# A change to a kernel

A Trainium2 kernel in raw Bass. Each change is traced through the code before it is run; then its result is given, and at the end why.

## The inputs

From the reference program:

~~~python
D_MODEL = 1024
BATCH = 1
SEQ = 256
DEPTH = 2
HEAD_DIM = 64
Q_BLOCK = 128
NSA_HEADS = 8
NSA_KV_HEADS = 2
CMP_LEN = 32
CMP_STRIDE = 16
CMP_HIDDEN = 256
SLC_LEN = 64
SLC_TOPN = 16
NSA_WINDOW = 512
FORCE_SCORE = 1e4
SB_HEADS = 4
SWA_HEADS = 4
SWA_KV_HEADS = 2
SWA_WINDOW = 128
NUM_BUCKETS = 32
MAX_DISTANCE = 128
N_BIAS_HEADS = NSA_HEADS + SWA_HEADS
D_FF = 2816
NORM_EPS = 1e-6
NEG_INF = -1e30
N_BRANCHES = 3
SPLIT_SIZES = (
    NSA_HEADS * HEAD_DIM,
    NSA_KV_HEADS * HEAD_DIM, NSA_KV_HEADS * HEAD_DIM,
    NSA_KV_HEADS * HEAD_DIM, NSA_KV_HEADS * HEAD_DIM,
    NSA_KV_HEADS * HEAD_DIM, NSA_KV_HEADS * HEAD_DIM,
    3 * NSA_HEADS,
    SB_HEADS * HEAD_DIM, SB_HEADS * HEAD_DIM, SB_HEADS * HEAD_DIM,
    SWA_HEADS * HEAD_DIM, SWA_KV_HEADS * HEAD_DIM, SWA_KV_HEADS * HEAD_DIM,
    N_BRANCHES * D_MODEL,
)
D_IN = sum(SPLIT_SIZES)
SPLIT_POINTS = tuple(int(p) for p in np.cumsum(SPLIT_SIZES)[:-1])
GRID_W = 64
CTX_LEN = 256
EPS = 1e-6
def setup_inputs(seed=0):
    out = dict(first_inputs(seed))
    for name, value in second_inputs(seed + 1).items():
        if name != "x":
            out[name + "_2"] = value
    return out
def setup_inputs(seed=0):
    import zlib
    import numpy as np
    out = dict(_drawn_inputs(seed))
    spreads = {}
    factors = {'ffn1_norm': 3.906,
     'mix_norm': 3.49,
     'nsa_q_norm': 8.0,
     'nsa_k_norm': 8.0,
     'swa_q_norm': 8.0,
     'swa_k_norm': 8.0,
     'swa_sinks': 62.592,
     'ffn2_norm': 4.733,
     'norm_mix_g_2': 4.305,
     'norm_mlp_g_2': 25.041,
     'hy_conv_b_2': 4.547,
     'attn_sink_2': 8.0,
     'final_g_2': 20.576,
     'ret_log_rate_2': 27.712,
     'od_w_in_2': 8.0,
     'od_w_out_2': 8.0}
    for name, (base, spread) in spreads.items():
        noise = np.random.default_rng([zlib.crc32(name.encode()), seed]).standard_normal(out[name].shape)
        drawn = base * np.exp(spread * noise) if base else spread * noise
        out[name] = jnp.asarray(drawn.astype(out[name].dtype))
    for name, factor in factors.items():
        out[name] = (out[name] * factor).astype(out[name].dtype)
    return out
~~~

## The kernel

This version passes the check below. Parts that the changes do not touch are left out, as marked.

~~~python
import concourse.bass as bass
from concourse import mybir
from contextlib import ExitStack
import numpy as np
F32 = mybir.dt.float32
F32R = mybir.dt.float32r
ALU = mybir.AluOpType
ACT = mybir.ActivationFunctionType
AX = mybir.AxisListType
NEG = -1e30
EPS = 1e-6
def table_onehot():
# ... lines 13 to 83 left out
ADA_AT = {(s, step): u for u, (s, step) in enumerate((s, step) for s in ("a0", "b0", "a1", "b1") for step in ADA[s])}
def turns():
    out = {}
    for (s, step), u in ADA_AT.items():
# ... lines 88 to 104 left out
        self.table[key] = token
    def at(self, *key):
        if not self.counted:
            return self.table.get(key)
        return self.table[key]
class Line:
    def __init__(self, marks, sem):
        self.marks, self.sem, self.n, self.seen = marks, sem, 0, {}
    def done(self, *keys):
        self.n += 1
        for key in keys:
            self.marks.put(key, (self.sem, self.n))
        return self.sem, 1
    def here(self, *key):
        self.marks.put(key, (self.sem, self.n))
    def last(self):
        return (self.sem, self.n)
    def new(self, *tokens):
        out = []
        for token in tokens:
            if token is not None and self.seen.get(token[0].name, 0) < token[1]:
                self.seen[token[0].name] = token[1]
                out.append(token)
        return out
class Landing:
    def __init__(self, marks, sem):
        self.marks, self.sem, self.n = marks, sem, 0
    def done(self, *keys):
        self.n += 16
        for key in keys:
            self.marks.put(key, (self.sem, self.n))
        return self.sem, 16
class Blank:
    def __getattr__(self, name):
        return self.op
    def op(self, *a, **k):
        return self
    def then_inc(self, *a):
        return self
class Ring:
    def __init__(self, banks):
        self.banks, self.turn, self.held, self.place = banks, 0, {}, {}
    def take(self, key):
        i = self.turn % 7
        self.turn += 1
        was, self.held[i] = self.held.get(i), key
        self.place[key] = i
        return self.banks[i], was
    def restart(self):
        self.turn, self.held = 0, {}
class Box:
    pass
class Map:
    def __init__(self, nc, ctx, t):
        self.t = t
        self.plain, self.rounded = [], []
        for i, n in enumerate((LOW, HIGH)):
            at = (nc.sbuf_base + 31) // 32 * 32
            self.plain.append(ctx.enter_context(nc.sbuf_tensor(f"plain{i}", [128, n], F32)))
# ... lines 164 to 169 stand in the diff
        self.lay()
        self.units, self.U, self.ada_of = [], {}, {}
        self.plan()
        self.split_units = [m for m, u in enumerate(self.units) if u[2] == "split"]
        self.split_turn = {m: n for n, m in enumerate(self.split_units)}
    def piece(self, tensors, o, n):
        return tensors[0][:, o:o + n] if o < LOW else tensors[1][:, o - LOW:o - LOW + n]
    def words(self, o, n):
        return self.piece(self.plain, o, n)
    def split_words(self, o, n):
        return self.piece(self.rounded, o, n)
    def seen(self, o, n):
        return self.split_words(o, n).bitcast(F32)
    def take(self, n):
        a = self.words(self.top, n)
        self.top += n
        assert self.top <= LOW + HIGH, self.top
        return a
    def take_split(self, n):
        o = self.top
        self.take(2 * n)
        return self.seen(o, n), self.split_words(o, n), self.split_words(o + n, n)
    def bank(self, *key):
        return self.banks[self.ring.place.get(key, 0)]
    def hx(self, k, lo, hi):
        return self.HSr[:, 0, k, lo:hi], self.HSr[:, 1, k, lo:hi]
    def part(self, m, k, c0, n=128):
        o = self.slot(m) + k * self.units[m][3] + c0
        return self.split_words(o, n), self.split_words(o + 2048, n)
    def raw(self, m):
        return self.words(RAW + 2048 * (m % AHEAD), self.units[m][1])
    def halves(self, m):
        width, raw, o = self.units[m][1], self.raw(m), self.slot(m)
        for a, n in ((0, width // 2), (width // 2, width - width // 2)):
            yield raw[:, a:a + n], self.split_words(o + a, n), self.seen(o + a, n), self.split_words(o + 2048 + a, n)
    def slot(self, m):
        return SPLIT + 4096 * (self.split_turn[m] % AHEAD)
    def before(self, m):
        n = self.split_turn[m] - AHEAD
        return self.split_units[n] if n >= 0 else None
    def is_split(self, m):
        return m < len(self.units) and self.units[m][2] == "split"
    def col(self, name, i=0, n=1):
        j = self.place[name] + i
        return self.cols[:, j:j + n]
    def scratch(self, n):
        b = Box()
        b.rstd = self.take(n)
        b.sq = [self.take(n), self.take(n)]
        b.tmp = [self.take(n), self.take(n)]
        b.four = b.tmp + b.sq
        b.acc = b.tmp[0]
        return b
    def lay(self):
        take, take_split = self.take, self.take_split
        self.base = take(769)
        self.ident, self.blk64 = self.base[:, 0:128], self.base[:, 128:256]
        self.strict, self.valid0 = self.base[:, 256:384], self.base[:, 384:385]
        self.sbmask = self.base[:, 385:769]
        self.ones, self.ones1024, self.ones512 = take(128), take(128), take(128)
        self.cols = take(360)
        self.sinks, self.asinks, self.lrate = take(8), take(8), take(8)
        self.epsc, self.onec, self.spare, self.nsinks, self.nasinks = take(1), take(1), take(1), take(8), take(8)
        self.relx = take(12)
# ... lines 234 to 238 left out
        self.cc = grid(take(16), c=8)
# ... lines 240 to 246 left out
        self.onehot = take(1024)
        self.rrow = [take(512) for _ in range(4)]
# ... lines 249 to 254 left out
        at = 0
# ... lines 256 to 269 left out
        at = 68
# ... lines 271 to 419 left out
    def unit(self, key, parts, width, kind="split", cols=256):
        self.U[key] = len(self.units)
        self.units.append((parts, width, kind, cols))
    def gather(self, key, k, *parts, kind="split"):
        cols = sum(p[1] for p in parts)
        lots, at = [], 0
        for src, n in parts:
            lots.append((0, 128, 0, k * cols, k, at, n, src.rearrange("(k p) n -> p k n", p=128)))
            at += n
        self.unit(key, lots, k * cols, kind, cols)
    def square(self, key, w, k0, k, c0, n, kind="split"):
# ... lines 431 to 477 left out
        self.gather((s, "nk"), 8, (w[:, 768:896], 128), (w[:, 1024:1152], 128))
        w1(0, 0)
        self.paired((s, "wq"), w, 2072, 2, 0, 2)
        w1(0, 1)
        self.square((s, "wk"), w, 0, 8, 2328, 128)
        values(0)
        w1(1, 0)
        values(1)
        for blk in range(12):
            if blk == 1:
                w1(1, 1)
            self.square((s, "bg", blk), w, 0, 8, 2584 + blk * 256, 256)
        un, ub, us = t["w_up_nsa"][l], t["w_up_sb"][l], t["w_up_swa"][l]
        for blk in range(4):
            cs = slice(blk * 256, blk * 256 + 256)
            parts = [(0, 128, 1024, 512, 2, 0, 256, ub[:, cs].rearrange("(k p) n -> p k n", p=128))]
            for g in range(2):
                p = (g * 64, g * 64 + 64)
                parts.append((*p, 0, 1024, 4, 0, 256, un[g * 256:g * 256 + 256, cs].rearrange("(k p) n -> p k n", p=64)))
                parts.append((*p, 1536, 512, 2, 0, 256, us[g * 128:g * 128 + 128, cs].rearrange("(k p) n -> p k n", p=64)))
            self.unit((s, "wu", blk), parts, 2048)
        for blk in range(4):
            self.square((s, "wo", blk), t["w_out"][l], 0, 8, blk * 256, 256)
    def plan_even(self):
        w, wo = self.t["ev_w_in_2"][0], self.t["ev_w_out_2"][0]
        for jj in range(2):
            self.paired(("e", "q", jj), w, 1536, 4, 2 * jj, 2)
        self.square(("e", "kv"), w, 0, 8, 2048, 256)
        for part, blk in ((1, 0), (2, 0), (1, 1), (2, 1), (0, 0), (0, 1)):
            self.square(("e", "cv", part, blk), w, 0, 8, part * 512 + blk * 256, 256)
        for blk in range(4):
            cs = slice(blk * 256, blk * 256 + 256)
            parts = [(0, 128, 0, 1024, 4, 0, 256, wo[0:512, cs].rearrange("(k p) n -> p k n", p=128))]
            for g in range(2):
                parts.append((g * 64, g * 64 + 64, 1024, 1024, 4, 0, 256,
                              wo[512 + g * 256:768 + g * 256, cs].rearrange("(k p) n -> p k n", p=64)))
            self.unit(("e", "wo", blk), parts, 2048)
    def plan_mlp(self, l):
        s, b = f"p{l}", self.mlp[l]
        for half in range(b.seqs):
            for blk in range(b.part // 2):
                self.square((s, "w1", half, blk), self.t["mlp_w1_2"][l], 0, 8, (half * b.part + blk * 2) * 128, 256)
            for blk in range(4):
                for k0 in range(0, b.part, 8):
                    self.square((s, "w2", half, blk, k0), self.t["mlp_w2_2"][l], half * b.part + k0, 8, blk * 256, 256)
    def plan_odd(self):
        w, wo = self.t["od_w_in_2"][0], self.t["od_w_out_2"][0]
        for h in range(4):
            self.square(("o", "k", h), w, 0, 8, 1024 + h * 256, 256)
            self.square(("o", "q", h), w, 0, 8, h * 256, 256)
            for half in range(2):
                self.square(("o", "v", h, half), w, 0, 8, 2048 + h * 512 + half * 256, 256)
            for d in range(2):
                for half in range(2):
                    self.square(("o", "g", h, d, half), w, 0, 8, 4096 + d * 2048 + h * 512 + half * 256, 256)
        for blk in range(4):
            for k0 in range(0, 16, 8):
                self.square(("o", "wo", blk, k0), wo, k0, 8, blk * 256, 256)
HN = {("q", 0): 0, ("q", 1): 1, "nk": 0, ("q", 2): 1, "wk": 0, "kc": 1}
# ... lines 537 to 542 stand in the diff
def tensor_program(pe, L, M):
    at, new, done, here, U = M.marks.at, L.new, L.done, L.here, M.U
    hx, part = M.hx, M.part
    ident, ones1024 = M.ident, M.ones1024
    def bank(*key):
        b, was = M.ring.take(key)
        if was is not None:
            for s in new(at("free", *was)):
                pe.wait_ge(*s)
        return b
    def ready(m):
        if M.units[m][2] == "raw":
            for s in new(at("raw", m)):
                pe.wait_ge(*s)
        else:
            for s in new(at("lo", m, 1)):
                pe.wait_ge(*s)
    def product(dst, pairs, first=True, last=True):
        n = len(pairs)
        for i, (a, b) in enumerate(pairs):
            pe.matmul(dst, a[0], b[0], start=first and i == 0, stop=False)
            pe.matmul(dst, a[0], b[1], start=False, stop=False)
            ins = pe.matmul(dst, a[1], b[0], start=False, stop=last and i == n - 1)
        return ins
    def plain(dst, pairs, first=True, last=True):
        n = len(pairs)
        for i, (a, b) in enumerate(pairs):
            ins = pe.matmul(dst, a, b, start=first and i == 0, stop=last and i == n - 1)
        return ins
    def turn(steps):
        for o, i in steps:
            ins = pe.transpose(o, i, ident[0:i.shape[0], 0:i.shape[0]])
        return ins
    def stage(was):
        for s in new(at("end", was, "act"), at("end", was, "dve"), at("end", was, "pool")):
            pe.wait_ge(*s)
    def flush(s, lo=0, hi=256, acc=None, sq=None):
        b = M.banks[7][:, lo:hi]
        for x in new(at(s, "acc", 6)):
            pe.wait_ge(*x)
        pe.matmul(b, ones1024, acc, start=True, stop=False)
        for x in new(at(s, "sq", 7)):
            pe.wait_ge(*x)
        pe.matmul(b, ones1024, sq, start=False, stop=True).then_inc(*done((s, "stat")))
    def spread(s, q, acc, sq, *ready_):
        b = M.banks[7]
        for x in new(*ready_):
            pe.wait_ge(*x)
        for tile in range(2):
            o, ts = b[:, 256 * q + tile:256 * q + tile + 1], slice(128 * tile, 128 * tile + 128)
            pe.matmul(o, acc[:, ts], ones1024[:, 0:1], start=True, stop=False)
            ins = pe.matmul(o, sq[:, ts], ones1024[:, 0:1], start=False, stop=True)
        ins.then_inc(*done((s, "stat", q)))
    def spread_two(s, q):
        cs = slice(256 * q, 256 * q + 256)
        spread(s, q, M.two.acc[:, cs], M.two.sq[1][:, cs], at(s, "acc", 6, q), at(s, "sq", 7, q))
    def broadcast(s, q):
        b = bank(s, "rstd", q)
        for x in new(at(s, "rcol", q)):
            pe.wait_ge(*x)
        for tile in range(2):
            ins = pe.matmul(b[:, 128 * tile:128 * tile + 128], M.rcol[:, 2 * q + tile:2 * q + tile + 1].to_broadcast([128, 128]), ident,
                            start=True, stop=True)
        ins.then_inc(*done((s, "rstd", q)))
    def opening(s, m, bs, sums, spreads):
        for q in (1, 0):
            cs = slice(256 * q, 256 * q + 256)
            for k in range(8):
                if q and k == 2:
                    sums()
                if q and k == 5:
                    spreads()
                for x in new(at("h", s, k, q)):
                    pe.wait_ge(*x)
                for j in range(2):
                    ins = product(bs[j][:, cs], [(part(m, k, j * 128), hx(k, cs.start, cs.stop))], k == 0, k == 7)
        return ins
    def flush_one(s):
        flush(s, 0, 256, M.one.acc, M.one.sq[1])
    def setup():
        for s in new(at("base")):
            pe.wait_ge(*s)
        for tile in range(2):
            for g in range(2):
                b = bank("in", tile, g)
                for s in new(at("x", tile)):
                    pe.wait_ge(*s)
                turn([(b[:, j * 128:j * 128 + 128], M.xin[:, tile, (4 * g + j) * 128:(4 * g + j + 1) * 128])
                      for j in range(4)]).then_inc(*done(("in", tile, g)))
        columns(0)
        here("end", "x", "pe")
    def columns(r):
        b = bank("cols", r)
        for s in new(at("rows", r)):
            pe.wait_ge(*s)
        turn([(b[:, 0:M.nrows[r]], M.R[r][0:M.nrows[r], :])]).then_inc(*done(("cols", r)))
    def prepare(step):
        if step == 0:
# ... lines 641 to 653 stand in the diff
            for s in new(at("fma", n, v, 7)):
                pe.wait_ge(*s)
            turn([(b[:, j * 128:j * 128 + 128], M.acc(n, v)[:, (4 * half + j) * 128:(4 * half + j + 1) * 128])
                  for j in range(4)]).then_inc(*done(("ada", n, v, half)))
    def context(step):
        if 3 <= step < 7:
            tile, g = divmod(step - 3, 2)
            b = bank("ctx", tile, g)
            for s in new(at("ctx")):
                pe.wait_ge(*s)
            turn([(b[:, j * 128:j * 128 + 128], M.cin[:, tile, (4 * g + j) * 128:(4 * g + j + 1) * 128])
                  for j in range(4)]).then_inc(*done(("ctx", tile, g)))
        elif step == 22:
            spread("c", 1, M.ctx_acc, M.ctx_sq[1], at("c", "acc", 6), at("c", "sq", 7))
        elif step == 24:
            broadcast("c", 1)
    def fill(s, step):
        if s == "a0" and step < 4:
            prepare(step)
        elif s == "b1":
            context(step)
        if (s, step) in TURNS:
            modulation(*TURNS[s, step])
    def ffn(s, was, l):
        f = M.ffn
        for blk in range(11):
            m = U[s, "g", blk]
            bs = [bank(s, "gu", blk, j) for j in range(2)]
            if blk == 0:
                for k in range(8):
                    for x in new(at("lo", m, k // 4), at("h", s, k)):
                        pe.wait_ge(*x)
                    for j in range(2):
                        ins = product(bs[j][:, 0:256], [(part(m, k, j * 128), hx(k, 0, 256))], k == 0, k == 7)
                ins.then_inc(*done(("unit", m)))
                if was == "x":
                    broadcast(was, 0)
                else:
                    flush_one(was)
            else:
                ready(m)
                for j in range(2):
                    ins = product(bs[j][:, 0:256], [(part(m, k, j * 128), hx(k, 0, 256)) for k in range(8)])
                ins.then_inc(*done(("unit", m)))
            fill(s, 2 * blk)
            m = U[s, "u", blk]
            ready(m)
            for j in range(2):
                keys = [("unit", m)] if j else []
                product(bs[j][:, 256:512], [(part(m, k, j * 128), hx(k, 0, 256)) for k in range(8)]).then_inc(
                    *done((s, "gu", blk, j), *keys))
            fill(s, 2 * blk + 1)
        for x in range(12):
            blk, k0 = x // 3, 8 * (x % 3)
            m = U[s, "d", blk, k0]
            if k0 == 0:
                bs = [bank(s, "d", 2 * blk + j) for j in range(2)]
            ready(m)
            for j in range(2):
# ... lines 713 to 723 left out
    def mixer(s, was, l):
        b_, a_ = M.mix, M.mix.att
        for x in new(*[at("flat", i) for i in range(8, 12)]):
            pe.wait_ge(*x)
        def project(m, js, b):
            ready(m)
            for x, j in enumerate(js):
# ... lines 731 to 755 left out
        def keyfactors():
            for x in new(at(s, "rq")):
                pe.wait_ge(*x)
            for name, n in (("nk", 4), ("wk", 2)):
                b = bank(s, name, "r")
                for c in range(n):
                    for g in range(2):
                        f = MS[name] + 2 * c + g
                        ins = pe.matmul(b[g * 64:g * 64 + 64, c * 128:c * 128 + 128], b_.rq[:, f:f + 1].to_broadcast([128, 64]),
# ... lines 765 to 799 left out
        for x in range(2):
            for k in range(8):
# ... lines 802 to 805 left out
                for e, m in enumerate((m0, m1)):
# ... lines 807 to 836 left out
        for half in range(2):
# ... lines 838 to 942 left out
        def third(x):
# ... lines 944 to 950 left out
            if kind == "n":
                for g, p in enumerate(ps):
                    pe.matmul(b[p, 0:128], b_.vc[0:15, g, :], b_.pct[0:15, 4 * g + j, i, :], start=True, stop=False)
            for r in range(2):
                for kt in range(mt):
                    c = r * mt + kt
                    for g, p in enumerate(ps):
# ... lines 958 to 1017 left out
    def even(was):
# ... lines 1019 to 1142 left out
        def spectrum(q):
            for kc in range(2):
                for a, mat in enumerate((b_.cm, b_.sm)):
# ... lines 1146 to 1234 left out
        for half in range(b_.seqs):
# ... lines 1236 to 1308 left out
    def odd(was):
# ... lines 1310 to 1322 left out
        for h in range(4):
# ... lines 1324 to 1350 left out
            for d in range(2):
# ... lines 1352 to 1366 left out
                for c2 in range(2):
# ... lines 1368 to 1370 left out
                    for e in range(2):
# ... lines 1372 to 1375 left out
                        for x, jt in enumerate(full):
# ... lines 1377 to 1436 left out
def scalar_program(act, L, M):
    at, new, done, here, U = M.marks.at, L.new, L.done, L.here, M.U
# ... lines 1439 to 1444 left out
        act.activation(top, raw, ACT.Copy, scale=1.0).then_inc(*done(("hi", m, half)))
# ... lines 1446 to 1471 left out
            act.activation(o, t, ACT.Copy, scale=1.0).then_inc(*done(("hx", s, c, q)))
    def square_part(s, c, q):
        cs = slice(256 * q, 256 * q + 256)
        for x in new(at(s, "x", c, q), at(s, "acc", c - 2)):
            act.wait_ge(*x)
        act.activation(M.two.sq[c % 2][:, cs], X[:, c, cs], ACT.Square, bias=0.0, scale=1.0).then_inc(*done((s, "sq", c, q)))
    def turn(s, was, shift):
        square_part(was, 6, 1)
        square_part(was, 7, 1)
        columnroot(was, 1)
        square_part(was, 6, 0)
        for i in range(16):
            if i == 3:
                square_part(was, 7, 0)
            if i == 5:
                columnroot(was, 0)
            opened(s, i, *((1, i) if i < 8 else (0, i - 8)), shift)
    def square(s, c, token, lo=0, hi_=256, sq=None):
        free = at(s, "acc", c - 2) if c >= 2 else None
        for x in new(token, free):
            act.wait_ge(*x)
        act.activation(sq[c % 2][:, 0:hi_ - lo], X[:, c, lo:hi_], ACT.Square, bias=0.0, scale=1.0).then_inc(*done((s, "sq", c)))
        if c == 1:
            act.activation(M.spare, M.epsc, ACT.Sqrt, bias=0.0, scale=1.0).then_inc(*done())
    def weighted(s, c, token, name, l):
        for x in new(token):
            act.wait_ge(*x)
        act.activation(HSr[:, 0, c, 0:256], X[:, c, 0:256], ACT.Copy, scale=col(f"{name}_norm", l * 8 + c)).then_inc(
            *done(("hx", s, c)))
    def early(s, c, token, l):
        for x in new(token):
            act.wait_ge(*x)
        act.activation(HSr[:, 0, c, 256:512], X[:, c, 0:256], ACT.Copy, scale=col("mix_norm", l * 8 + c)).then_inc(
            *done(("earlyhi", s, c)))
    def setup():
        for dst, src in M.rows[0]:
            act.dma_start(dst, src).then_inc(*M.land("rows0").done(("rows", 0)))
        for tile in range(2):
            for s in new(at("x", tile)):
                act.wait_ge(*s)
            act.activation(M.xsq[tile], M.xin[:, tile, :], ACT.Square, bias=0.0, scale=1.0 / 32,
                           accum_out=M.rcol[:, tile:tile + 1]).then_inc(*done(("mean", tile)))
        hi_half(0, 0)
        for c in range(2):
            weighted("a0", c, at("colsv", 0), "ffn1", 0)
        hi_half(0, 1)
        for c in range(2, 8):
            weighted("a0", c, at("colsv", 0), "ffn1", 0)
        for s in new(at("set", "epsc"), at("mean", 1)):
            act.wait_ge(*s)
        act.activation(M.rcol[:, 0:2], M.rcol[:, 0:2], ACT.Sqrt, bias=M.epsc, scale=1.0).then_inc(*done(("x", "root", 0)))
        here("end", "x", "act")
    def prepare(step):
        if step == 0:
            for s in new(at("small")):
                act.wait_ge(*s)
            act.activation(M.lrate, M.lrate, ACT.Exp, bias=0.0, scale=1.0).then_inc(*done(("lrate",)))
            for s in new(at("colsv", 2)):
                act.wait_ge(*s)
# ... lines 1531 to 1545 stand in the diff
            if g == 1:
                b = M.bank("ctx", tile, g)
                for s in new(at("ctx", tile, g)):
                    act.wait_ge(*s)
                act.activation(X[:, 4:8, 256 + tile * 128:384 + tile * 128], grid(b[:, :], c=4), ACT.Copy, scale=1.0).then_inc(
                    *done(("ctxin", tile, g), ("free", "ctx", tile, g)))
        elif 7 <= step < 15:
            for s in new(at("ctxin", 1, 0), at("ctxin", 1, 1)):
                act.wait_ge(*s)
            square("c", step - 7, None, 256, 512, M.ctx_sq)
        elif step == 23:
            columnroot("c", 1)
        elif step == 24:
            for s in new(at("c", "rstd", 1)):
                act.wait_ge(*s)
            act.activation(M.crstd, M.bank("c", "rstd", 1)[:, 0:256], ACT.Copy, scale=1.0).then_inc(
                *done(("crstd",), ("free", "c", "rstd", 1)))
        elif 25 <= step < 33:
            c = step - 25
            for s in new(at("ctmp", c), at("h", "e", c - 2, 1) if c >= 2 else None):
                act.wait_ge(*s)
            act.activation(M.cfull[c % 2], M.ctmp[c % 2], ACT.Identity, bias=M.MODS[0][:, c, 1:2],
                           scale=M.GM[0][:, c, 1:2]).then_inc(*done(("cfull", c)))
            for s in new(at("cfull", c)):
                act.wait_ge(*s)
            act.activation(HSr[:, 0, c, 256:512], M.cfull[c % 2], ACT.Copy, scale=1.0).then_inc(*done(("hx", "e", c, 1)))
    def fill(s, step):
        if s == "a0" and step < 4:
            prepare(step)
        elif s == "b1":
            context(step)
        if (s, step) in ADA_AT:
            hi(U["ada", ADA_AT[s, step]] + 3)
    def ffn(s, was, l):
        f = M.ffn
        stage(was)
        if s == "a0":
            hi(U[s, "g", 0] + 1)
        hi(U[s, "g", 0] + 2)
        for blk in range(11):
            if blk == 0 and s != "a0":
                root(was, M.one.rstd)
            hi(U[s, "g", blk] + 3)
            fill(s, 2 * blk)
            early_next = s != "a0" and blk < 10
            if early_next:
                hi(U[s, "u", blk] + 3)
                fill(s, 2 * blk + 1)
            for j in range(2):
                c = 2 * blk + j
                for x in new(at(s, "g", c)):
                    act.wait_ge(*x)
                act.activation(f.sg[:, c % 4, :], f.sg[:, c % 4, :], ACT.Silu, bias=0.0, scale=1.0).then_inc(*done((s, "silu", c)))
            for j in range(2):
                c = 2 * blk + j
                for x in new(at(s, "gu", c)):
                    act.wait_ge(*x)
                act.activation(f.hr[:, c, :], f.sg[:, c % 4, :], ACT.Copy, scale=1.0).then_inc(*done((s, "hidhi", c)))
            if not early_next:
# ... lines 1605 to 1641 left out
    def mixer(s, was, l):
        b_, a_ = M.mix, M.mix.att
        stage(was)
        for x in new(*[at("flat", i) for i in range(8, 12)]):
# ... lines 1646 to 1652 left out
        def headsq(name, src, n, free=None):
# ... lines 1654 to 1754 left out
        act.activation(M.spare, M.epsc, ACT.Exp, bias=0.0, scale=1.0).then_inc(*done())
# ... lines 1756 to 1820 left out
    def even(was):
        b_, a_, s = M.ev, M.ev.att, "e"
        stage(was)
        act.dma_start(b_.CE, M.t["c_even"]).then_inc(*M.land("phase0").done(("ce",)))
# ... lines 1825 to 1830 left out
        act.dma_start(b_.CD, M.t["c_dft"]).then_inc(*M.land("phase1").done())
        act.dma_start(b_.w1[0:33, :], M.t["hy_w1_2"][0]).then_inc(*M.land("phase1").done())
        act.dma_start(b_.w2[0:64, :], M.t["hy_w2_2"][0]).then_inc(*M.land("phase1").done(("dft",)))
# ... lines 1834 to 1866 left out
        def decays():
            for x in new(at(s, "cvo", 2, 3), at(s, "qk", 4)):
                act.wait_ge(*x)
            act.dma_start(b_.w3[0:64, :], M.t["hy_w3_2"][0]).then_inc(*M.land("phase0").done())
            act.dma_start(b_.dec_, M.t["hy_decay_2"].rearrange("a d n -> (a d n)").partition_broadcast(128)).then_inc(
                *M.land("phase0").done(("decay",)))
# ... lines 1873 to 1984 left out
        for half in range(b_.seqs):
# ... lines 1986 to 2022 left out
    def odd(was):
        b_, s = M.od, "o"
        stage(was)
        act.dma_start(b_.CO, M.t["c_odd"]).then_inc(*M.land("phase0").done(("co",)))
# ... lines 2027 to 2074 left out
                                   bias=0.0, scale=1.0).then_inc(*done((s, "osq", h, d, c2)))
                if gates:
                    gate(h, *gates.pop(0))
                for x in new(at(s, "n", h, d), at(s, "ogated", h, 0) if d else (at(s, "ogated", h - 1, 1) if h else None)):
                    act.wait_ge(*x)
                act.activation(b_.rs, M.bank(s, "n", h, d)[:, 0:256], ACT.Sqrt, bias=M.epsc, scale=1.0).then_inc(
                    *done((s, "rroot", h, d), ("free", s, "n", h, d)))
                if h == 3 and d == 1:
                    hi(U[s, "wo", 0, 0] + 3)
                    for c2 in range(2):
                        c = 12 + 2 * c2
                        for x in new(at(s, "gated", 3, 1, c2)):
                            act.wait_ge(*x)
                        act.activation(b_.Yr[:, c:c + 2, :], b_.Y[:, c:c + 2, :], ACT.Copy, scale=1.0).then_inc(
                            *done((s, "yh", c)))
        for x in new(at(s, "worked", "dve"), at(s, "worked", "pool")):
            act.wait_ge(*x)
        for blk in range(4):
            for k0 in range(0, 16, 8):
                if 0 < 2 * blk + k0 // 8 < 7:
                    hi(U[s, "wo", blk, k0] + 3)
                if k0 == 8:
                    for j in range(2):
                        o = 2 * blk + j
                        b1 = M.mlp[1]
                        if o == 0:
                            act.activation(b1.Wr[:, :, 256:258], M.MODS[1][:, 24:32, 0:1].to_broadcast([128, 8, 2]), ACT.Copy, scale=1.0).then_inc(*done(("shifthi", "p1")))
                        for x in new(at(s, "x", o)):
                            act.wait_ge(*x)
                        act.activation(b1.Wr[:, o, 0:256], X[:, o, 0:256], ACT.Copy, scale=M.GM[1][:, 8 + o, 0:1]).then_inc(
                            *done(("earlyhi", "p1", o)))
                        square(s, o, at(s, "x", o), 0, 256, M.two.sq)
        here("end", s, "act")
    def finish(was):
        columnroot(was, 0)
        for tile in range(2):
            for s in new(at(was, "rcol", 0), at("out", tile, 1)):
                act.wait_ge(*s)
            act.activation(M.O[:, tile, 512:1024], M.bank("out", tile, 1)[:, :], ACT.Copy, scale=M.rcol[:, tile:tile + 1]).then_inc(
                *done(("O", tile, 1), ("free", "out", tile, 1)))
    setup()
    ffn("a0", "x", 0)
    mixer("m0", "a0", 0)
    ffn("b0", "m0", 0)
    ffn("a1", "b0", 1)
    mixer("m1", "a1", 1)
    ffn("b1", "m1", 1)
    even("b1")
    mlp("p0", "e", 0)
    odd("p0")
    mlp("p1", "o", 1)
    finish("p1")
def vector_program(dve, L, M):
    at, new, done, here, U = M.marks.at, L.new, L.done, L.here, M.U
    X, HSf, HSr, col = M.X, M.HSf, M.HSr, M.col
    MUL, ADD, SUB = ALU.mult, ALU.add, ALU.subtract
    def summed(m):
        u = M.ada_of[m]
        n, part = divmod(u, 4)
# ... lines 2134 to 2140 stand in the diff
            for v in vecs:
                acc = M.acc(n, v)
                keys = [("fma", n, v, k)] + ([("unit", m)] if i and v == vecs[-1] else [])
                if k == 0:
                    last = [(a, w) for a in range(n) for w in CHUNKS[a][2] if M.acc(a, w) is acc]
                    for s in new(at("raw", m), at("ada", *last[-1], 1) if last else None):
                        dve.wait_ge(*s)
                    dve.tensor_scalar(acc, raw[:, i, :], M.cc[:, k, v:v + 1], None, MUL).then_inc(*done(*keys))
                else:
                    for s in new(at("raw", m), at("fma", n, v, k - 1)):
                        dve.wait_ge(*s)
                    dve.scalar_tensor_tensor(acc, raw[:, i, :], M.cc[:, k, v:v + 1], acc, MUL, ADD).then_inc(*done(*keys))
    def lo(m):
        if m in M.ada_of:
            summed(m)
        if not M.is_split(m):
            return
        for half in range(2):
            lo_half(m, half)
    def lo_half(m, half):
        raw, _, top, low = list(M.halves(m))[half]
        for s in new(at("hi", m, half)):
            dve.wait_ge(*s)
        dve.tensor_tensor(low, raw, top, SUB).then_inc(*done(("lo", m, half)))
    def stage(was):
        for s in new(at("end", was, "pe"), at("end", was, "act"), at("end", was, "pool"), L.last()):
            dve.wait_ge(*s)
    def root(s, rstd, lo_=0, hi_=256):
        for x in new(at(s, "root")):
            dve.wait_ge(*x)
        r = rstd[:, lo_:hi_]
        dve.reciprocal(r, r).then_inc(*done((s, "rstd")))
    def columnrec(s, q):
        for x in new(at(s, "root", q)):
            dve.wait_ge(*x)
        r = M.rcol[:, 2 * q:2 * q + 2]
        dve.reciprocal(r, r).then_inc(*done((s, "rcol", q)))
    def scaled(s, was, i, q, c, weight):
        cs = slice(256 * q, 256 * q + 256)
        older = None if i < 4 else at("h", s, (i - 4) % 8, 1 if i < 12 and s in ("p0", "o") else 0)
        for x in new(at(was, "rstd", q), older):
            dve.wait_ge(*x)
        dve.scalar_tensor_tensor(M.four[s][i % 4], X[:, c, cs], weight(c, q), M.bank(was, "rstd", q)[:, 0:256], MUL,
                                 MUL).then_inc(*done(("tmp", s, c, q), *([("free", was, "rstd", q)] if c == 7 and s != "p1" else [])))
    def rest(s, i, q, c, shift):
        cs = slice(256 * q, 256 * q + 256)
        for x in new(at("hx", s, c, q)):
            dve.wait_ge(*x)
        dve.scalar_tensor_tensor(HSr[:, 1, c, cs], M.four[s][i % 4], shift(c, q), HSf[:, 0, c, cs], ADD, SUB).then_inc(
            *done(("h", s, c, q)))
    def turn(s, was, weight, shift, add):
        def part(i):
            return (1, i) if i < 8 else (0, i - 8)
        add(6, 1)
        add(7, 1)
        columnrec(was, 1)
        add(6, 0)
        for i in range(16):
            if i % 2 == 0 and i:
# ... lines 2200 to 2230 left out
    def columns(r):
        for s in new(at("cols", r)):
            dve.wait_ge(*s)
        dve.tensor_copy(M.cols[:, r * 120:r * 120 + M.nrows[r]], M.bank("cols", r)[:, 0:M.nrows[r]]).then_inc(
            *done(("colsv", r), ("free", "cols", r)))
# ... lines 2236 to 2267 left out
        for half in range(2):
# ... lines 2269 to 2297 left out
        if (s, step) in ADA_AT:
            lo(U["ada", ADA_AT[s, step]] + 3)
        if (s, step) in TURNS:
# ... lines 2301 to 2359 left out
                dve.tensor_tensor(sv, v, bias, ADD).then_inc(*done(("free", s, "sc", x, g)))
            elif len(scales) == 1:
                dve.scalar_tensor_tensor(sv, v, scales[0], bias, MUL, ADD).then_inc(*done(("free", s, "sc", x, g)))
# ... lines 2363 to 2397 left out
    def mixer(s, was, l):
        b_, a_ = M.mix, M.mix.att
        stage(was)
        for x in new(*[at("flat", i) for i in range(8, 12)]):
# ... lines 2402 to 2486 left out
            dve.tensor_tensor(b_.Yr[p, 1, c, q0:q0 + n], src, b_.Yf[p, 0, c, q0:q0 + n], SUB).then_inc(*done(("free", *name)))
        for name, dst, x_ in (("sq", b_.sq, 0.125), ("sk", b_.sk, 1.0)):
            for x in new(at(s, "sqk")):
                dve.wait_ge(*x)
            dve.scalar_tensor_tensor(dst, grid(M.bank(s, name)[:, :], c=2), x_,
                                     M.one.rstd.unsqueeze(1).to_broadcast([128, 2, 256]), MUL, MUL).then_inc(
# ... lines 2493 to 2500 left out
        def windows(kv):
            turned = M.bank(s, "ncs")
            for g in range(2):
                for par in range(2):
# ... lines 2505 to 2511 left out
                    dve.tensor_tensor(b_.B[kv][lo_:lo_ + 64, :, g * 15:g * 15 + 15], win,
                                      pos[lo_:lo_ + 64, :].unsqueeze(2).to_broadcast([64, 16, 15]), ADD).then_inc(*done(*keys))
# ... lines 2514 to 2559 left out
        def least():
            for g in range(2):
                v = M.bank(s, "pc", g)[:, 0:128].rearrange("p (r i n) -> p r i n", r=4, i=2)
                o = b_.pc[:, 8 * g:8 * g + 8, :].rearrange("p (r i) n -> p r i n", i=2)
                for i in range(2):
                    bias = b_.Tn[:, 4 * g:4 * g + 4, 128 * (1 - i) + 31:128 * (1 - i) + 256:16]
                    f = b_.rq[:, 2 * i + g:16:4].unsqueeze(2).to_broadcast([128, 4, 15])
# ... lines 2567 to 2578 left out
            dve.tensor_tensor(pv, pv, mx.unsqueeze(2).to_broadcast([128, 16, 15]), SUB).then_inc(*done((s, "pcm")))
        def gated():
# ... lines 2581 to 2595 left out
            dve.tensor_tensor(pv, pv, rs.unsqueeze(2).to_broadcast([128, 16, 15]), MUL).then_inc(*done((s, "pc", "s")))
        def nsink(x, g):
            return M.nsinks[:, 4 * l + 2 * g:4 * l + 2 * g + 2] if b_.jobs[x][0] == "w" else None
        def first(x):
# ... lines 2600 to 2602 left out
            for g in range(2):
                if kind == "n":
                    h = 4 * g + j
                    bias = b_.Tn[:, h:h + 1, 0:256] if i else b_.Tn[:, h:h + 1, 128:256]
                    greatest(s, a_, x, g, 2, n, bias.to_broadcast([128, 2, n]), None,
# ... lines 2608 to 2669 left out
                    dve.tensor_tensor(b_.Ml[:, o, :], tm[:, 0, :], b_.Mf[:, o, :], SUB).then_inc(*done((s, "M", o)))
# ... lines 2671 to 2912 left out
        for half in range(b_.seqs):
# ... lines 2914 to 2942 left out
    def odd(was):
# ... lines 2944 to 2946 left out
        def tail(h, d):
            for c2 in range(2):
# ... lines 2949 to 2951 left out
                dve.tensor_tensor(o, grid(M.bank(s, "o", h, d, c2)[:, :], c=2),
                                  b_.rs.unsqueeze(1).to_broadcast([128, 2, 256]), MUL).then_inc(
# ... lines 2954 to 3043 left out
        for blk in range(4):
            for k0 in range(0, 16, 8):
                if k0 == 8:
                    for j in range(2):
# ... lines 3048 to 3050 left out
                        if o == 0:
                            for x in new(at("shifthi", "p1")):
                                dve.wait_ge(*x)
                            dve.tensor_tensor(b1.Wl[:, :, 256:258], M.MODS[1][:, 24:32, 0:1].to_broadcast([128, 8, 2]), b1.Wf[:, :, 256:258],
# ... lines 3055 to 3085 left out
def gpsimd_program(pool, L, M):
    at, new, done, here, U = M.marks.at, L.new, L.done, L.here, M.U
    MUL, ADD, SUB = ALU.mult, ALU.add, ALU.subtract
    def lo(m):
        if not M.is_split(m):
            return
        for half, (raw, _, top, low) in enumerate(M.halves(m)):
# ... lines 3093 to 3129 left out
    def setup():
        for name, dst, v in (("ones", M.ones, 1.0), ("ones1024", M.ones1024, 1.0 / 1024), ("ones512", M.ones512, 1.0 / 512),
                             ("epsc", M.epsc, EPS), ("relx", M.relx[32:33, :], 1.0), ("onec", M.onec, 1.0)):
# ... lines 3133 to 3181 left out
            pool.tensor_tensor(b_.Ml[:, o, :], b_.tm[o % 3][:, 0, :], b_.Mf[:, o, :], SUB).then_inc(*done((s, "M", o)))
# ... lines 3183 to 3257 left out
def sync_program(sp, L, M, out):
    at, new, U, t = M.marks.at, L.new, M.U, M.t
    def load(m):
        parts, width, kind, _ = M.units[m]
# ... lines 3262 to 3266 left out
        for lo, hi, off, n, k, c0, cols, src in parts:
            dst = raw[lo:hi, off:off + n].rearrange("p (k n) -> p k n", k=k)[:, :, c0:c0 + cols]
            sp.dma_start(dst, src).then_inc(*M.land(f"raw{m % AHEAD}").done(("raw", m)))
    sp.dma_start(M.base, t["c_base"]).then_inc(*M.land("base").done(("base",)))
    for i in range(2):
        sp.dma_start(M.xin[:, i:i + 1, :], t["x"][:, i * 128:i * 128 + 128, :].rearrange("b p d -> p b d")).then_inc(
            *M.land(f"x{i}").done(("x", i)))
    for m in range(AHEAD):
        load(m)
    for r in (1, 2):
        for dst, src in M.rows[r]:
            sp.dma_start(dst, src).then_inc(*M.land(f"rows{r}").done(("rows", r)))
    for dst, src in ((M.sinks, t["swa_sinks"].rearrange("l h -> (l h)").partition_broadcast(128)),
                     (M.asinks, t["attn_sink_2"].rearrange("l h -> (l h)").partition_broadcast(128)),
                     (M.lrate, t["ret_log_rate_2"].rearrange("l a h -> (l a h)").partition_broadcast(128)),
                     (M.relx[0:32, :], t["rel_bias"]), (M.onehot[0:33, :], t["c_onehot"])):
        sp.dma_start(dst, src).then_inc(*M.land("small").done(("small",)))
    for m in range(AHEAD, len(M.units)):
        load(m)
        for l in range(2):
            s = f"m{l}"
            h = m - U[s, "nq", 0]
            if 0 <= h < 12:
                for x in new(*[at("end", f"a{l}", e) for e in ("pe", "act", "dve", "pool")], at("flat", h)):
                    sp.wait_ge(*x)
                if h == 2:
                    for kv, name in enumerate(("nsa_cmp_k_w2", "nsa_cmp_v_w2")):
                        sp.dma_start(grid(M.mix.w2[:, 128 * kv:128 * kv + 128], k=2),
                                     t[name][l].rearrange("(k p) n -> p k n", p=128)).then_inc(*M.land("compress").done((s, "w2")))
                n = 384 if h < 8 else 256
                dst = M.mix.Tn[:, h, :] if h < 8 else M.mix.Tw[:, h - 8, :]
                sp.dma_start(dst, bass.AP(M.flat, h * 128 * 512 + 127, [[511, 128], [1, n]])).then_inc(
                    *M.land("bias").done((s, "T")))
        if m == U["b1", "g", 0] + 4:
            for x in new(at("end", "m1", "pe"), at("end", "m1", "act"), at("end", "m1", "dve"), at("end", "m1", "pool")):
                sp.wait_ge(*x)
            sp.dma_start(M.cin, t["ctx_2"].rearrange("b (c p) d -> p (b c) d", p=128)).then_inc(*M.land("ctx").done(("ctx",)))
    for tile in range(2):
        for g in range(2):
            for s in new(at("O", tile, g)):
                sp.wait_ge(*s)
            sp.dma_start(out[0, tile * 128:tile * 128 + 128, 512 * g:512 * g + 512], M.O[:, tile, 512 * g:512 * g + 512]).then_inc(
                *M.land("out").done(("sent",)))
    for s in new(at("sent")):
        sp.wait_ge(*s)
def build(nc, t, out):
    ctx = ExitStack()
    with ctx:
        M = Map(nc, ctx, t)
# ... lines 3316 to 3318 left out
        M.marks = Marks()
        def land(name):
            if name not in landings:
                if name not in sems:
                    sems[name] = ctx.enter_context(nc.semaphore(f"landed_{name}"))
                landings[name] = Landing(M.marks, sems[name])
            return landings[name]
        M.land = land
# ... lines 3327 to 3333 left out
        M.marks.counted = True
# ... lines 3335 to 3352 left out
def kernel(**inputs):
# ... lines 3354 to 3361 left out
    for name, a in every.items():
        a = _np.ascontiguousarray(a)
        arrays[f"in_{name}"] = a
        args[name] = nc.dram_tensor(f"in_{name}", a.shape, _mybir.dt.from_np(a.dtype), kind="ExternalInput").ap()
    out = nc.dram_tensor("out_0", (1, 256, 1024), _mybir.dt.float32, kind="ExternalOutput").ap()
# ... lines 3367 to 3369 left out
~~~

## The check

Each version is built for the chip and then run in the instruction-level simulator with its race detector on. The run must end, and the outputs must be finite and agree with the reference within bounds. A version can fail by a data race, a semaphore race, a deadlock, NaN or inf, wrong values, a read of memory that it has not written, or a refusal by the build. The simulator fills memory that was never written with NaN and refuses most reads of bytes that still belong to an earlier tile. The race detector takes semaphore waits and drains, with what follows from them, as order. Queue order serves between TensorE's matmuls and transposes, except in the row-tile case below; on another engine it does not order a compute instruction's write after an earlier compute instruction's read, whatever the distance. It also counts as data races, when nothing orders them, two engines on one PSUM bank and 32-partition quadrant, reads included; two matmuls from different row tiles of one tiling mode into one bank and quadrant; and two Pool instructions in which different Q7 cores both read or both write the same 16 partitions, the cores being counted from each operand's start partition. A wait on an engine's compute instruction covers its earlier compute instructions. Most reads of SBUF or PSUM bytes last written under another tensor's name are refused, padding included.

## Change 1, to the kernel above

~~~diff
--- before.py
+++ after.py
@@ -164,6 +164,7 @@
             self.rounded.append(nc.alloc_sbuf_tensor_at(f"rounded{i}", [128, n], F32R, offset=at))
         self.banks = [ctx.enter_context(nc.psum_tensor(f"bank{i}", [128, 512], F32)) for i in range(8)]
         self.flat = nc.dram_tensor("bias_rows", [12, 128 * 512], F32, kind="Internal")
+        self.row = nc.dram_tensor("bias_row", [12, 512], F32, kind="Internal")
         self.ring = Ring(self.banks)
         self.top = LOW
         self.place = {}
@@ -537,6 +538,7 @@
 MS = {("q", 0): 0, ("q", 1): 8, ("q", 2): 16, "nk": 24, "wk": 32}
 HNWAS = {("q", 0): None, ("q", 1): None, "nk": ("q", 0), ("q", 2): ("q", 1), "wk": "nk", "kc": ("q", 2)}
 CONV = [(part, blk, jj) for part, blk in ((1, 0), (2, 0), (1, 1), (2, 1), (0, 0), (0, 1)) for jj in range(2)]
+REL = [(0, 8), (8, 12)]
 WINDOW = [[0, None, 256, 128], [384, 256, 128, 0]]
 BESIDE = [("conv", 0)] + [slot for i in range(12) for slot in (
     ("conv", i + 1) if i < 11 else None, {2: ("net", 0), 4: ("net", 1), 8: ("decays", 0), 10: ("size", 0)}.get(i))]
@@ -641,13 +643,13 @@
             columns(1)
             columns(2)
         elif step < 4:
-            for h in range(4 * step - 4, 4 * step):
-                b = bank("rel", h)
-                half = 0 if h < 8 else 512
+            if step < 3:
+                g = step - 1
+                b, (h0, h1) = bank("rel", g), REL[g]
                 for s in new(at("small"), at("set", "relx")):
                     pe.wait_ge(*s)
-                pe.matmul(b[:, :], M.relx[0:33, h:h + 1].to_broadcast([33, 128]), M.onehot[0:33, half:half + 512],
-                          start=True, stop=True).then_inc(*done(("rel", h)))
+                pe.matmul(b[0:h1 - h0, :], M.relx[0:33, h0:h1], M.onehot[0:33, 512 * g:512 * g + 512],
+                          start=True, stop=True).then_inc(*done(("rel", g)))
     def modulation(n, v):
         for half in range(2):
             b = bank("ada", n, v, half)
@@ -1531,15 +1533,25 @@
             act.activation(M.cc[:, :, 0], col("c_2", 0, 8), ACT.Silu, bias=0.0, scale=1.0).then_inc(*done())
             act.activation(M.cc[:, :, 1], col("c_ctx_2", 0, 8), ACT.Silu, bias=0.0, scale=1.0).then_inc(*done(("cc",)))
         elif step < 4:
-            for h in range(4 * step - 4, 4 * step):
-                b = M.bank("rel", h)
-                for s in new(at("rel", h), at("flat", h - 4) if h >= 4 else None):
+            if step < 3:
+                g = step - 1
+                h0, h1 = REL[g]
+                row = M.rrow[g][0:h1 - h0, :]
+                for s in new(at("rel", g)):
                     act.wait_ge(*s)
-                act.activation(M.rrow[h % 4], b[:, :], ACT.Copy, scale=1.0).then_inc(*done(("rrow", h), ("free", "rel", h)))
-                for s in new(at("rrow", h)):
+                act.activation(row, M.bank("rel", g)[0:h1 - h0, :], ACT.Copy, scale=1.0).then_inc(
+                    *done(("rrow", g), ("free", "rel", g)))
+                for s in new(at("rrow", g)):
                     act.wait_ge(*s)
-                act.dma_start(M.flat[h, :].rearrange("(p n) -> p n", n=512), M.rrow[h % 4]).then_inc(
-                    *M.land(f"flat{h % 4}").done(("flat", h)))
+                act.dma_start(M.row[h0:h1, :], row).then_inc(*M.land(f"row{g}").done(("row", g)))
+            else:
+                for g, (h0, h1) in enumerate(REL):
+                    for s in new(at("row", g)):
+                        act.wait_ge(*s)
+                    for h in range(h0, h1, 4):
+                        act.dma_start(M.flat[h:h + 4, :].rearrange("h (p n) -> h p n", n=512),
+                                      M.row[h:h + 4, :].unsqueeze(1).broadcast_to([4, 128, 512])).then_inc(
+                            *M.land(f"flat{h // 4}").done(*[("flat", i) for i in range(h, h + 4)]))
     def context(step):
         if 3 <= step < 7:
             tile, g = divmod(step - 3, 2)
@@ -2134,7 +2146,7 @@
         vecs = CHUNKS[n][2]
         raw = M.raw(m).rearrange("p (k n) -> p k n", k=2)
         if u == 0:
-            for s in new(at("cc"), at("cols", 1), at("cols", 2), at("rel", 11), *[at("flat", h) for h in range(8, 12)]):
+            for s in new(at("cc"), at("cols", 1), at("cols", 2), at("rel", 1), *[at("flat", h) for h in range(8, 12)]):
                 dve.wait_ge(*s)
         for i in range(2):
             k = 2 * part + i
~~~

### Trace

1. The hunks in order.
 - Map gains `self.row`, an Internal DRAM tensor [12, 512].
 - A module constant `REL = [(0, 8), (8, 12)]` is added.
 - PE `prepare`: twelve matmuls into [128, 512] become two, into `b[0:8, :]` and `b[0:4, :]`. The ring is taken 2 times, not 12.
 - ACT `prepare`: twelve copies and twelve DMAs become two copies into `M.rrow[0]` and `M.rrow[1]`, two DMAs to `M.row` (semaphores row0, row1), then three DRAM-to-DRAM DMAs into `M.flat` (flat0, flat1, flat2). The wait `at("flat", h - 4)` is gone.
 - DVE `summed`: `at("rel", 11)` becomes `at("rel", 1)`.

2. Does the new matmul give the same numbers? The old stationary was one column of `relx` broadcast to 128, so every partition held head h's row. The new one is `M.relx[0:33, h0:h1]`, K=33 and M=8 or 4, against `M.onehot[0:33, 512 * g:512 * g + 512]`. Output partition i is head h0+i. Old `half` was 0 for h<8 and 512 otherwise. With g=0 covering 0..7 and g=1 covering 8..11, the halves match. N=512 fp32 fills exactly one bank, both operands are fp32 SBUF at partition 0, and the output starts at partition 0, so the tile position is legal.

3. Are the sources of that matmul written? `relx[0:32]` and `onehot[0:33]` land under "small", and row 32 is set under `at("set", "relx")`. The line `for s in new(at("small"), at("set", "relx")):` remains in front of the first matmul, and both matmuls are on the same engine. The inputs are covered.

4. What does removing ten takes do to the ring? Each take waits for the free of the take seven earlier. By hand: `in` takes are 1..4, cols 0 is 5, gu block 0 is 6 and 7, the x rstd broadcast is 8, cols 1 and 2 are 9 and 10. At step 1 rel 0 is take 11, index 3, behind in(1,1). Block 1's pair are 12 and 13, behind cols 0 and gu(0,0). At step 2 rel 1 is take 14, index 6, behind gu(0,1). Block 2's pair are 15 and 16, behind x rstd and cols 1. Block 3's pair are 17 and 18, behind cols 2 and rel 0; take 21 is behind rel 1. After that every pair of takes is seven apart as before, so only the bank numbers move, and readers find them through `M.bank`.

5. Can one of those waits close a cycle? The tightest is rel 1 waiting for gu(0,1). That free comes after block 0's up product. PE has issued the up product before; ACT runs block 0's silu loop before its step 2. In the old order rel 0..3 at step 1 were takes 11..14, so take 14 waited on the same gu(0,1) a step earlier, and ACT's step 1 in turn waited for rel 3. So the free of gu(0,1) cannot need anything of ACT past step 1. Rel 0 waits only for in(1,1), emptied from the setup. The holders of rel 0 and rel 1 are released by ACT steps 1 and 2, which wait just for the matmuls. No cycle appears.

6. Bank sharing: ACT reads `M.bank("rel", g)[0:h1 - h0, :]` after `at("rel", g)` and puts `("free", "rel", g)`, the key that PE's next holder of the bank waits on. Only the 8 or 4 written partitions are read, so stale partitions of the bank are not touched. The next user of a bank starts again with start=True or a transpose. The Trainium skill (PSUM) says that a first_mm matmul clears bits over the bank for the quadrants it writes; bits left on quadrants 1..3 by earlier users are cleared by whatever next begins a group there. There is no bank conflict here.

7. ACT's SBUF chain. The copy into `row` increments under `("rrow", g)`, and `for s in new(at("rrow", g)):` precedes the row DMA, so issue order is not relied on. Each of rrow[0] and rrow[1] is written once, so no reuse guard is needed in place of the removed `at("flat", h - 4)`. rrow[2] and rrow[3] are now idle and nothing printed reads them.

8. The DRAM staging. Row DMA g writes `M.row[h0:h1, :]` from an [8, 512] or [4, 512] tile, with row0 or row1 reaching 16. In step 3, g=0 waits row0, then issues h=0 and h=4; g=1 waits row1, then issues h=8. Rows read are 0..3, 4..7, 8..11, each landed. The skill's DMA page says that two DMAs on one queue are not ordered and that the full increment means landed; this wait is exactly that. The shapes are `[4, 128, 512]` on both sides, the source repeating with step 0, which that page allows for a source. Descriptors are 2 KiB runs, 512 per DMA, far from 65,535 per engine. The destination names each element once.

9. Is `broadcast_to` a method of the access pattern? The printed code uses `to_broadcast`, `partition_broadcast` and `unsqueeze`; `broadcast_to` is not seen elsewhere in printed lines. This cannot be settled from the page and stays as a build risk.

10. The readers of `flat`. Sync waits `at("flat", h)` for each h before its bias DMA. `done(*[("flat", i) for i in range(h, h + 4)])` stamps all four heads with the same token, value 16 on flat0, 1 or 2. With h=0 the wait is flat0≥16, with h=5 flat1≥16, with h=11 flat2≥16. One DMA per semaphore, so no partial counts mix. The read starts at 127 and ends at 127+511·127+383 = 65407, below 65536. Contents equal the former ones: each of 128 rows repeats the head's row.

11. What did flat 8..11 guard elsewhere? Formerly they were the last on four semaphores and so covered all twelve DMA reads of rrow. Now they name flat2 only; flat0 and flat1 may still be in flight. Question: does DVE's `summed`, or a mixer, overwrite something those two read? They read DRAM `M.row`, not SBUF. The SBUF reads are those of row0 and row1, and ACT waited for both before issuing the h=8 DMA, so flat2≥16 follows them. Onehot's last reader is rel 1, and the wait on it covers rel 0. The layout lines that show which bytes alias are left out, but every SBUF reader of rrow and onehot is covered.

12. Semaphores: flat3 disappears, row0 and row1 appear, a net of one more; the total is not printed. Hidden lines that still named `("rel", 11)` would fail in the counted pass, but none printed does.

13. Weighing. Values, bank holds, DMA order and reuse all trace clean. The riskiest new access is the DRAM read of `M.row` by the broadcast DMA, closed by `for s in new(at("row", g)):`; next is the reuse of rrow with flat0 and flat1 in flight, closed by ACT's two row waits before flat2. What remains is whether the builder takes `broadcast_to`. The forecast is a pass.

Verdict before the run: it passes the check (chance of passing: 85 in 100).

### Result

The version passed the check.

## Why change 1 passed

A near version failed with a semaphore race:

~~~text
SemaphoreRace: SP (I-27159) waits for semaphore $108 landed_flat0 >= 16, which can be met by Activation (I-18105) (incremented it to 16) and also by Activation (I-18106) (incremented it to 32): on hardware the wait may pass after either.
~~~

From that version to this one:

~~~diff
--- before.py
+++ after.py
@@ -1552,5 +1552,5 @@
                         act.dma_start(M.flat[h:h + 4, :].rearrange("h (p n) -> h p n", n=512),
                                       M.row[h:h + 4, :].unsqueeze(1).broadcast_to([4, 128, 512])).then_inc(
-                            *M.land(f"flat{g}").done(*[("flat", i) for i in range(h, h + 4)]))
+                            *M.land(f"flat{h // 4}").done(*[("flat", i) for i in range(h, h + 4)]))
     def context(step):
         if 3 <= step < 7:
~~~

The easiest place to break is the pair of broadcast DMAs that the `g` = 0 loop issues back to back, `h` = 0 and `h` = 4, with no wait between them. `M.land(f"flat{h // 4}")` gives the three DMAs flat0, flat1 and flat2, so each semaphore gets one increment of 16, and the wait of sync through `at("flat", h)` has one possible source.

The near version wrote `M.land(f"flat{g}")`. There `h` = 0 and `h` = 4 both land on flat0, with tokens 16 and 32. Its message says that SP waits for `landed_flat0 >= 16` and that Activation I-18105 (to 16) or I-18106 (to 32) can meet it. The two ids are likely the `h` = 0 and `h` = 4 DMAs.

The rule comes from the message, and the Trainium skill's DMA page supports it: two DMAs in flight on one semaphore can fill each other's count, so there should be one semaphore per in-flight slot. In the kernel before the change, heads also shared flat0 to flat3, but ACT's `at("flat", h - 4) if h >= 4` waited for one DMA before it went on to the next on that semaphore. The change removed that wait.

The staging read is kept right by `for s in new(at("row", g)):`.

On a chip. No chip run of this version is shown, and a pass in the simulator leaves that open.

The trace in hindsight. Step 10 decided it: "One DMA per semaphore, so no partial counts mix", which is the difference from the near version. Recounted: take 11 has index 3 and take 14 index 6; 127 + 511·127 + 383 = 65407; 4·128 = 512 runs; semaphores net one more. All agree with the code. Step 13 ranked the `M.row` read as the riskiest access, while the near version's run broke at the flat semaphores that step 10 had closed. The pass settles step 9's doubt: the builder takes `broadcast_to`. It also shows that no left-out line failed over `("rel", 11)`, the doubt of step 12. Step 11 leaned on unseen aliasing but closed through printed waits. The ring count of steps 4 and 5 assumes no `modulation` take that early; `TURNS` is left out.

To carry over. When several DMAs are merged or regrouped and a wait between them is dropped, list each completion semaphore with every DMA that increments it, and check that no two on one semaphore can be in flight while another engine waits for the first count.
